# A change to a kernel

A Trainium2 kernel in Tile. Each change is traced through the code before it is run; then its result is given, and at the end why.

## The inputs

From the reference program:

~~~python
D_MODEL = 1024
BATCH = 1
SEQ = 2048
DEPTH = 1
EXPAND = 2
D_MIX = EXPAND * D_MODEL
D_CONV = D_MIX // 2
D_LRU = D_MIX - D_CONV
N_CONV_HEADS = 8
N_LRU_HEADS = 16
LRU_HEAD_DIM = D_LRU // N_LRU_HEADS
SHORT_CONV_WIDTH = 3
LRU_CONV_WIDTH = 4
RG_LRU_C = 8.0
RMS_EPS = 1e-6
IN_COLS = 4 * D_CONV + 2 * D_LRU
kernel_name = "hymba_shortconv_rglru_hybrid"
_drawn_inputs = setup_inputs
def setup_inputs(seed: int = 0) -> dict:
    key = jax.random.key(seed)
    ks = jax.random.split(key, 16)
    f32 = jnp.float32
    x = jax.random.normal(ks[0], (BATCH, SEQ, D_MODEL), f32)
    ln_g = 1.0 + 0.02 * jax.random.normal(ks[1], (D_MODEL,), f32)
    w_in = jax.random.normal(ks[2], (D_MODEL, IN_COLS), f32) * D_MODEL ** -0.5
    conv_w = jax.random.normal(ks[3], (SHORT_CONV_WIDTH, D_CONV), f32) * SHORT_CONV_WIDTH ** -0.5
    lru_conv_w = jax.random.normal(ks[4], (LRU_CONV_WIDTH, D_LRU), f32) * LRU_CONV_WIDTH ** -0.5
    lru_conv_b = 0.02 * jax.random.normal(ks[5], (D_LRU,), f32)
    w_a = jax.random.normal(ks[6], (N_LRU_HEADS, LRU_HEAD_DIM, LRU_HEAD_DIM), f32) * LRU_HEAD_DIM ** -0.5
    b_a = 0.02 * jax.random.normal(ks[7], (D_LRU,), f32)
    w_i = jax.random.normal(ks[8], (N_LRU_HEADS, LRU_HEAD_DIM, LRU_HEAD_DIM), f32) * LRU_HEAD_DIM ** -0.5
    b_i = 0.02 * jax.random.normal(ks[9], (D_LRU,), f32)
    a_init = jax.random.uniform(ks[10], (D_LRU,), f32, minval=0.9, maxval=0.999)
    lam = jnp.log(a_init) - jnp.log1p(-a_init)
    conv_out_g = 1.0 + 0.02 * jax.random.normal(ks[11], (D_CONV,), f32)
    lru_out_g = 1.0 + 0.02 * jax.random.normal(ks[12], (D_LRU,), f32)
    w_out = jax.random.normal(ks[13], (D_MIX, D_MODEL), f32) * D_MIX ** -0.5
    final_g = 1.0 + 0.02 * jax.random.normal(ks[14], (D_MODEL,), f32)
    return {"x": x, "ln_g": ln_g, "w_in": w_in, "conv_w": conv_w,
            "lru_conv_w": lru_conv_w, "lru_conv_b": lru_conv_b,
            "w_a": w_a, "b_a": b_a, "w_i": w_i, "b_i": b_i, "lam": lam,
            "conv_out_g": conv_out_g, "lru_out_g": lru_out_g,
            "w_out": w_out, "final_g": final_g}
def setup_inputs(seed=0):
    import zlib
    import numpy as np
    out = dict(_drawn_inputs(seed))
    spreads = {}
    factors = {'ln_g': 2.87,
     'b_a': 8.0,
     'b_i': 8.0,
     'conv_out_g': 32.34,
     'lru_out_g': 32.691,
     'final_g': 8.26,
     'lru_conv_b': 3.058}
    for name, (base, spread) in spreads.items():
        noise = np.random.default_rng([zlib.crc32(name.encode()), seed]).standard_normal(out[name].shape)
        drawn = base * np.exp(spread * noise) if base else spread * noise
        out[name] = __import__('jax').numpy.asarray(drawn.astype(out[name].dtype))
    for name, factor in factors.items():
        out[name] = (out[name] * factor).astype(out[name].dtype)
    return out
~~~

## The kernel

This version passes the check below. Parts that the changes do not touch are left out, as marked.

~~~python
from contextlib import ExitStack
import numpy as np
import concourse.bass as bass
import concourse.bacc as bacc
import concourse.tile as tile
from concourse import mybir
from concourse.bass_utils import run_bass_kernel_spmd
from concourse.masks import make_identity
from concourse._compat import with_exitstack
F32 = mybir.dt.float32
F32R = mybir.dt.float32r
AF = mybir.ActivationFunctionType
ALU = mybir.AluOpType
P = 128
D = 1024
S = 2048
C = 512
NC = S // C
NB = C // P
KT = D // P
# ... lines 21 to 28 left out
def hymba_kernel(ctx: ExitStack, tc: tile.TileContext, x, xt, w_in, par, lamc, w_gate, w_out, final_g, out):
    nc = tc.nc
    tp_ = ctx.enter_context(tc.tile_pool(name="tset", bufs=1))
    sp = ctx.enter_context(tc.tile_pool(name="sset", bufs=7))
    rawp = ctx.enter_context(tc.tile_pool(name="rawp", bufs=8))
    work = ctx.enter_context(tc.tile_pool(name="work", bufs=1))
# ... lines 35 to 37 left out
    pss = ctx.enter_context(tc.tile_pool(name="pss", bufs=2, space=bass.MemoryType.PSUM))
# ... lines 39 to 49 left out
        return work.tile([P, n], dt, tag=tag, bufs=bufs, name=name)
# ... lines 51 to 83 left out
    def make_klam():
        w = [small.tile([P, KT], F32, tag=f"kl{j}", name="kl") for j in range(4)]
        neg, s, s2, acc = w
        nc.vector.tensor_scalar(out=neg, in0=lam, scalar1=-1.0, scalar2=None, op0=ALU.mult)
# ... lines 88 to 90 left out
        return lambda: klam_rest(neg, s, s2, acc)
    def klam_rest(neg, s, s2, acc):
        nc.vector.tensor_scalar(out=acc, in0=s, scalar1=2.0, scalar2=None, op0=ALU.add)
        nc.vector.reciprocal(out=acc, in_=acc)
        nc.vector.tensor_tensor(out=s, in0=s, in1=acc, op=ALU.mult)
        nc.vector.tensor_tensor(out=s2, in0=s, in1=s, op=ALU.mult)
        nc.vector.tensor_scalar(out=acc, in0=s2, scalar1=1.0 / 15, scalar2=1.0 / 13,
                                op0=ALU.mult, op1=ALU.add)
        for k in (11, 9, 7, 5, 3):
            nc.vector.tensor_tensor(out=acc, in0=acc, in1=s2, op=ALU.mult)
            nc.vector.tensor_scalar(out=acc, in0=acc, scalar1=1.0 / k, scalar2=None, op0=ALU.add)
        nc.vector.tensor_tensor(out=acc, in0=acc, in1=s2, op=ALU.mult)
        nc.vector.tensor_tensor(out=acc, in0=acc, in1=s, op=ALU.mult)
        nc.vector.tensor_tensor(out=acc, in0=acc, in1=s, op=ALU.add)
        nc.vector.tensor_scalar(out=neg, in0=neg, scalar1=0.0, scalar2=None, op0=ALU.max)
        nc.vector.scalar_tensor_tensor(out=acc, in0=acc, scalar=2.0, in1=neg,
                                       op0=ALU.mult, op1=ALU.add)
        nc.vector.tensor_scalar(out=nklam, in0=acc, scalar1=4.0, scalar2=None, op0=ALU.mult)
        nc.vector.tensor_scalar(out=klam, in0=acc, scalar1=-8.0, scalar2=None, op0=ALU.mult)
    due = []
    work_on = [None]
    def at(slots, *fs):
        if slots == 0:
            for f in fs:
                f()
        else:
            due.append([slots, fs])
# ... lines 118 to 129 left out
    def low(v, hl, eng=None):
        tt(hl[1], v, hl[0].bitcast(F32), ALU.subtract, eng)
    held = [None]
    def defer(f):
        if held[0] is None:
            f()
        else:
            held[0].append(f)
    def release():
        fs, held[0] = held[0] or (), None
        for f in fs:
            f()
    def s_tile(dst, i):
        t = sp.tile([P, 2, C], F32R, tag="s", name="s")
        dst[i] = (t[:, 0, :], t[:, 1, :])
        return t
    def s_plan(n, r, dst):
        a11, a12, a21, a22 = r
        t, tiles = {}, {}
        def add(i):
            if i == 2:
                t[2] = aux("s1")
                tt(t[2], a21, a22, ALU.add)
            elif i == 1:
                t[1] = aux("s2")
                tt(t[1], t[2], a11, ALU.subtract)
            elif i == 3:
                tt(a21, a11, a21, ALU.subtract)
            else:
                tt(t[1], a12, t[1], ALU.subtract)
        def val(i):
            return {0: a11, 1: t.get(1), 2: t.get(2), 3: a21, 4: a12, 5: t.get(1), 6: a22}[i]
        def hi(i):
            tiles[i] = s_tile(dst, i)
            nc.scalar.copy(dst[i][0], val(i))
        def lo(i, eng=None):
# ... lines 166 to 172 stand in the diff
                lambda: (defer(lambda: hi(3)), lo(1)),
                lambda: (hi(2), lo(3), add(5)),
# ... lines 175 to 181 stand in the diff
    def s_loads(src, dst, order=ORDER, at_=ORDER):
        def one(i, q):
            tile_ = s_tile(dst, i)
            nc.sync.dma_start(tile_.bitcast(F32), src[q])
        return [lambda: None] + [lambda i=i, q=q: one(i, q) for i, q in zip(order, at_)]
    home = {i: i for i in range(7)}
    def t_tile(i, j):
        hi = tp_.tile([P, C], F32R, tag=f"th{home[i]}{j}", name="th")
        lo = tp_.tile([P, C], F32R, tag=f"tl{home[i]}{j}", name="tl")
        return hi, lo
    class TPrep:
        def __init__(self, j, r, dst):
            self.j, self.r, self.dst, self.t = j, r, dst, {}
        def val(self, i):
            b11, b12, b21, b22 = (self.r.get(n) for n in range(4))
            return {0: b11, 1: self.t.get(1), 2: self.t.get(2), 3: b12, 4: b21, 5: b22,
                    6: self.t.get(1)}[i]
        def hi(self, i, v=None):
            self.dst[i, self.j] = hl = t_tile(i, self.j)
            nc.scalar.copy(hl[0], self.val(i) if v is None else v)
        def lo(self, i, eng=None, v=None):
            low(self.val(i) if v is None else v, self.dst[i, self.j], eng)
    steps = [(kind, 0, k) for k in range(KT) for kind in "lab"]
    steps += [(kind, 1, k) for kind, k in zip("lablab", (0, 1, 1, 1, 0, 0))]
    steps += [(kind, 1, k) for k in range(2, KT) for kind in "lab"]
    steps += [("o", 0, m) for m in range(KT)]
    steps += [("o", 1, m) for m in (2, 3, 4, 5, 6, 7, 0, 1)]
    X_LATE = (0, 1)
    cols = {"l": (GLX, GLG), "a": (GC, GX), "b": (GB, GG)}
    def set_of(n):
        kind, h, _ = steps[n]
        return h + (2 if kind == "o" else 0)
    def opens(n):
        return n > 0 and set_of(n) != set_of(n - 1)
    def load_z(h, m, zr, wait):
        r = [piece("raw") for _ in range(4)]
        fs = []
        for i in range(2):
# ... lines 220 to 232 left out
            for q in range(2):
# ... lines 234 to 239 left out
                elif q == 1:
                    norms(z2, (1 - h) * KT, KT)
                zq = zq.rearrange("p (k t) -> p k t", k=NB)
                fs.append(lambda zz=zz, zq=zq: tt(zz, zz, zq, ALU.mult))
# ... lines 244 to 247 left out
    def load_s(n, d=2):
        kind, h, k = steps[n]
        if kind == "o":
            return load_z(h, k, True, d)[0]
        r = [piece("raw") for _ in range(4)]
        r[1], r[2] = r[2], r[1]
        for i in range(2):
            for q in range(2):
                nc.sync.dma_start(r[2 * i + q], w_in[cols[kind][i] + k, q])
        return r
# ... lines 258 to 274 left out
    def jobs():
        tjobs = [(t, j) for t in (2, 3) for j in range(NB)]
        for ph, m in ((0, 0), (0, 1), (1, 2), (1, 3)):
# ... lines 278 to 301 left out
            def more():
                if b:
# ... lines 304 to 307 left out
                    at(1, lambda: [nc.sync.dma_start(to[n], v) for n, v in enumerate((b22, b11, b12, b21))])
# ... lines 309 to 316 left out
            else:
                items = [(n, v, nothing) for n, v in enumerate((a12, a22, a11, a21))]
            for n, (i, v, after) in enumerate(items):
# ... lines 320 to 325 left out
                nc.scalar.copy(t[:, 0:C], v)
# ... lines 327 to 346 left out
    class Change:
# ... lines 348 to 356 left out
        def cut(self, todo):
            for i, j in todo:
                if (i, j) not in self.dst:
                    self.dst[i, j] = t_tile(i, j)
                nc.scalar.copy(self.dst[i, j][0], self.r[i, j])
            for i, j in todo:
                low(self.r[i, j], self.dst[i, j])
# ... lines 364 to 402 left out
        def of_w(self, q):
# ... lines 404 to 410 left out
            if q in (6, 7, 9, 15):
                self.place((3, 1, 2, 6)[(6, 7, 9, 15).index(q)])
# ... lines 413 to 415 left out
        def place(self, i):
            for j in range(NB):
                th, tl = self.dst[i, j] = t_tile(i, j)
                self.r[i, j] = tl.bitcast(F32)
                nc.sync.dma_start(self.r[i, j], td[self.t, j][(1, 2, 3, 6).index(i)])
# ... lines 421 to 426 left out
    def norm_rows(b):
# ... lines 428 to 430 left out
        nc.scalar.activation(out=junk, in_=x0[b], func=AF.Square, accum_out=ss)
        nc.scalar.activation(out=rs, in_=ss, func=AF.Sqrt, scale=1.0 / D, bias=eps)
        nc.vector.reciprocal(out=rs, in_=rs)
        nc.vector.tensor_scalar(out=x0[b], in0=x0[b], scalar1=rs, scalar2=0.0, op0=ALU.mult, op1=ALU.add)
# ... lines 435 to 438 left out
        for _ in range(n):
            nc.tensor.transpose(spun[0][:, 0:P], ident, ident)
    def turn(c, kt, dst, act):
        pool, tag = ((pss, "s"), (psu, "u"))[act]
        tp = pool.tile([P, C], F32, tag=tag, name="tp")
        for b in range(NB):
            nc.tensor.transpose(tp[:, b * P:(b + 1) * P], x0[c * NB + b][:, kt * P:(kt + 1) * P], ident)
        g = pt[:, LN_G + kt:LN_G + kt + 1]
        if act:
            nc.scalar.activation(out=dst, in_=tp, func=AF.Copy, scale=g)
        else:
            nc.vector.tensor_scalar(out=dst, in0=tp, scalar1=g, scalar2=None, op0=ALU.mult)
    def second_half():
        rs, rst = [small.tile([P, R], F32, tag=f"rs{n}", name="rs4") for n in range(2)]
        nc.vector.memset(rs, 1.0)
        def rows(c, b, ss):
            t = wt("hl", "xrow", bufs=HL)
            r0 = ((2 + c) * NB + b) * P
            nc.sync.dma_start(t, x[r0:r0 + P, :])
            at(3, lambda: nc.scalar.activation(out=t, in_=t, func=AF.Square, accum_out=ss[:, b:b + 1]))
        def root(c, ss):
            def store():
                for q in range(P // R):
                    nc.sync.dma_start(rsx[c][:, q * R:(q + 1) * R], rst[q * R:q * R + NB, :])
            nc.scalar.activation(out=rs[:, 0:NB], in_=ss, func=AF.Sqrt, scale=1.0 / D, bias=eps)
            at(1, lambda: nc.vector.reciprocal(out=rs[:, 0:NB], in_=rs[:, 0:NB]))
            at(1, lambda: nc.vector.transpose(rst, rs))
            at(3, store)
        def cols(c, kt):
            t2 = wt("hl", "xcol", bufs=HL)
            rb, t = t2[:, 0:C], t2[:, C:2 * C]
            nc.sync.dma_start(rb.rearrange("p (b q) -> p b q", b=NB),
                              rsx[c].rearrange("(o b) p -> o b p", o=1).broadcast_to((P, NB, P)))
            nc.sync.dma_start(t, xt[kt * P:(kt + 1) * P, (2 + c) * C:(3 + c) * C])
            at(3, lambda: nc.vector.scalar_tensor_tensor(
# ... lines 474 to 480 stand in the diff
                at(free.pop(0) - 7, lambda c=c, b=b: rows(c, b, ss[c]))
            at(free[0] - 6, lambda c=c: root(c, ss[c]))
        for c in range(2):
            for kt in range(KT):
                at(free.pop(1) - 7, lambda c=c, kt=kt: cols(c, kt))
    normed = [False, False]
    sums, summed = [None], [0]
    def head_norms(h):
        sm_ = sums[0]
        rt, = hl_tile("rt")
        rh, rl = rt[:, 0:C], rt[:, C:2 * C]
        d = 2 if h else 0
        at(6 + d, lambda: hl_done(1))
        v = {}
        def split():
            nc.scalar.copy(rh, sm_)
            tt(rl, sm_, rh.bitcast(F32), ALU.subtract)
        def add():
            v["ps"] = pss.tile([P, C], F32, tag="s", name="norm_ps")[:NR, 0:KT * R]
            parts = [(n, q) for n in range(2) for q in (rh, rl)]
            for m, (n, q) in enumerate(parts):
                nc.tensor.matmul(v["ps"], sel[n], q[:, (1 - n) * KT * R:(2 - n) * KT * R],
                                 start=m == 0, stop=m == 3)
        def root():
            v["rs"] = aux("hn")[:NR, 0:KT * R]
            nc.vector.transpose(v["rs"], v["ps"])
            nc.scalar.activation(out=v["rs"], in_=v["rs"], func=AF.Sqrt, scale=inv_hd, bias=eps[:NR])
        def store():
            for w in range(3):
                k0 = (w + 1) % 3 * KT
                for q in range(4):
                    p0 = w * R + q * 8
                    nc.sync.dma_start(
                        rsd[h].rearrange("i b k t -> (i b) k t")[:, k0:k0 + KT, q * R:(q + 1) * R],
                        v["rs"][p0:p0 + 8].rearrange("p (k r) -> p k r", k=KT))
# ... lines 516 to 531 left out
    def finish(d0, h, kt, y, sil, gain, to=None):
        z = sil if to is None else to
        def f1():
            nc.vector.scalar_tensor_tensor(out=z, in0=y, scalar=gain, in1=sil,
                                           op0=ALU.mult, op1=ALU.mult)
# ... lines 537 to 542 left out
        at(d0 + 2, lambda: nc.scalar.activation(out=y, in_=y, func=AF.Square))
        at(d0 + 3, lambda: head_sums(h, kt, y))
    def silu(g, late=0, eng=None):
# ... lines 546 to 550 left out
        at(4 + late, lambda: tt(g, g, sg[0], ALU.mult, eng or nc.gpsimd))
    def load_gate_w(k):
# ... lines 553 to 556 left out
        def part():
            nc.gpsimd.tensor_scalar(out=bh, in0=bd, scalar1=1.0, scalar2=0.0, op0=ALU.mult, op1=ALU.add)
            nc.gpsimd.tensor_tensor(out=bl, in0=bd, in1=bh.bitcast(F32), op=ALU.subtract)
        at(3, part)
# ... lines 561 to 563 left out
    def lru(h, k, late=0, early=0):
        o1 = wt("o1", "xl", n=N2 + 4)
# ... lines 566 to 568 left out
        else:
            nc.scalar.copy(o1[:, 0:4], hx[:, k, :])
# ... lines 571 to 576 left out
        def cj(j):
            nc.vector.scalar_tensor_tensor(out=v["u"], in0=o1[:, 1 + j:1 + j + N2], scalar=lw[j],
                                           in1=v["u"], op0=ALU.mult, op1=ALU.add)
        def keep():
            if h == 0:
                nc.scalar.copy(hx[:, k, :], o1[:, N2:N2 + 4])
        def sth():
            v["st"] = st = hl_tile("st", 2)
            at(6, lambda: hl_done(2))
            for j, hi in enumerate((LO, HI)):
                nc.scalar.copy(st[j][hi], v["u"][hi])
        def stl():
            st = v["st"]
            for i in range(2):
                sl = slice(i * C, (i + 1) * C)
                for j, (hi, lo) in enumerate(((LO, HI), (HI, LO))):
                    tt(st[j][lo, sl], v["u"][hi, sl], st[j][hi, sl].bitcast(F32), ALU.subtract)
        def gates(i):
# ... lines 595 to 598 left out
            for j in range(2):
                ps.append(pss.tile([P, C], F32, tag="s", name="gate"))
# ... lines 601 to 603 left out
        def sigs(i):
            sl = slice(i * C, (i + 1) * C)
            for j, (hi, lo) in enumerate(((LO, HI), (HI, LO))):
                for g_, src, bias in ((v["r"], hi, BA), (v["i"], lo, BI)):
                    nc.scalar.activation(out=g_[hi, sl], in_=v["ps"][j][src], func=AF.Sigmoid,
                                         bias=pt[src, bias + k:bias + k + 1])
        def s0():
            tt(v["u"], v["i"], v["u"], ALU.mult)
        def s1():
            v["T"] = wt("ig", "T", bufs=IG)
            nc.scalar.activation(out=v["T"], in_=v["r"], func=AF.Tanh, scale=nklam[:, k:k + 1])
        def s1b():
            nc.scalar.activation(out=v["r"], in_=v["r"], func=AF.Exp, scale=klam[:, k:k + 1])
        def s2():
            nc.scalar.activation(out=v["T"], in_=v["T"], func=AF.Sqrt)
        def s3():
            nc.vector.scalar_tensor_tensor(out=v["u"], in0=v["r"], scalar=1.0, in1=v["u"],
                                           op0=ALU.add, op1=ALU.mult)
        def s4():
            tt(v["u"], v["T"], v["u"], ALU.mult)
        def s5():
            r = v["r"]
            init = 0.0 if h == 0 else hl[:, k:k + 1]
            nc.vector.tensor_tensor_scan(out=r, data0=r, data1=v["u"], initial=init,
                                         op0=ALU.mult, op1=ALU.add)
# ... lines 629 to 634 left out
        def put(which, bank, other):
            dst = {11: o1[:, 4:4 + C], 12: o1[:, 4 + C:4 + N2], 21: g[:, 0:C], 22: g[:, C:N2]}[which]
            combine(dst, bank, other)
            if other is RAW:
                return
            if which == 12:
                at(1, c0)
                at(2, lambda: cj(1), lambda: cj(2), keep, gw)
                at(3, lambda: cj(3))
                for slots, *fs in ((5 - early, sth), (6 - early, stl), (8, lambda: gates(0)), (8, lambda: sigs(0)),
                                   (10, lambda: gates(1)), (11 - h - early, lambda: sigs(1)), (12, s1, s0),
                                   (13, s1b), (14, s2, s3), (15, s4), (16, s5), (17, out_)):
                    at(slots + late, *fs)
            if which == 21:
                silu(g, late, nc.vector if late or not h else None)
        return put
    RAW = "raw"
    def combine(dst, bank, other):
        if other is None or other is RAW:
            nc.scalar.copy(dst, bank)
        elif other is rsb.get(0):
            tt(dst, dst if bank is None else bank, other, ALU.mult)
# ... lines 657 to 660 left out
    def conv_a(h, k):
# ... lines 662 to 665 left out
        else:
            at(4, lambda: nc.scalar.copy(p[:, 2:4], hp[:, k, :]))
# ... lines 668 to 671 left out
        def mj(j):
            nc.vector.scalar_tensor_tensor(out=tcur["t"], in0=p[:, 2 + j:2 + j + N2], scalar=cw[j],
                                           in1=tcur["t"], op0=ALU.mult, op1=ALU.add)
        def keep():
            if h == 0:
                nc.scalar.copy(hp[:, k, :], p[:, 2 + N2:4 + N2])
        def put(which, bank, other):
            if which in (11, 12):
                combine(p[:, 4:4 + C] if which == 11 else p[:, 4 + C:4 + N2], bank, other)
            else:
                if which not in xx:
                    xx[which] = aux("xx")
                combine(xx[which], bank, other)
                if other is RAW:
                    return
            if which == 12:
                at(1, lambda: tt(p[:, 4 + C:4 + N2], p[:, 4 + C:4 + N2], xx[22], ALU.mult))
            if which == 21:
                tt(p[:, 4:4 + C], p[:, 4:4 + C], xx[21], ALU.mult)
                at(1, lambda: defer(m1))
                at(2, lambda: mj(1), lambda: mj(2), keep)
        return put
    def conv_b(h, k):
        g = wt("o2", "gb", bufs=O2)
        def put(which, bank, other):
            t = tcur["t"]
            if which == 11 and other is None:
                tt(t[:, 0:C], bank, t[:, 0:C], ALU.mult)
            elif which == 11:
                tt(other, bank, other, ALU.add)
                tt(t[:, 0:C], other, t[:, 0:C], ALU.mult)
            elif which == 12 and other is None:
                tt(t[:, C:N2], bank, t[:, C:N2], ALU.mult)
            elif which == 12:
                tt(other, bank, other, ALU.add)
                tt(t[:, C:N2], other, t[:, C:N2], ALU.mult)
            else:
                combine(g[:, 0:C] if which == 21 else g[:, C:N2], bank, other)
            if which == 21:
                silu(g, 0, None if h else nc.vector)
                finish(5 if h and k == KT - 1 else 6, h, k, t, g, pt[:, CG + k:CG + k + 1])
        return put
    fg = [None]
    sm_u2, sm_q1 = [None], [None]
    def outp(ph, m):
# ... lines 717 to 730 left out
        def rows(first, i):
            load(i)
            first.append(row(i))
        last = ph == 1 and m == 1
        if ph == 1 and m in X_LATE:
# ... lines 736 to 739 left out
            at(3 if last else 4, lambda: (add[0](), add.append(row(order[1]))))
            at(5 if last else 7, lambda: add[1]())
        elif ph == 1 or m not in X_LATE:
# ... lines 743 to 745 left out
        def fin(i):
# ... lines 747 to 756 left out
            def f1():
                nc.scalar.activation(out=xr[i], in_=ob[i], func=AF.Square, accum_out=rs)
                nc.scalar.activation(out=rs, in_=rs, func=AF.Sqrt, scale=1.0 / D, bias=eps)
            def f2():
                nc.vector.reciprocal(out=rs, in_=rs)
                nc.vector.scalar_tensor_tensor(out=ob[i], in0=ob[i], scalar=rs, in1=fg[0],
                                               op0=ALU.mult, op1=ALU.mult)
# ... lines 764 to 769 left out
        def put(which, bank, other):
            i, d = which // 10 - 1, which % 10 - 1
            combine(ob[i][:, d * C:(d + 1) * C], bank, other)
            if which == 12:
                fin(0)
            if which == 21:
                fin(1)
        half = [slice(d * C, (d + 1) * C) for d in range(2)]
        sq = [small.tile([P, 4], F32, tag="sq", bufs=2, name="sq") for _ in range(2)] if last else None
        def square(i, d, n):
            nc.scalar.activation(out=xr[i][:, half[d]], in_=ob[i][:, half[d]], func=AF.Square,
                                 accum_out=sq[i][:, n:n + 1])
        def bias(i):
            nc.vector.tensor_scalar(out=sq[i][:, 1:2], in0=sq[i][:, 0:1], scalar1=1.0 / D, scalar2=EPS,
                                    op0=ALU.mult, op1=ALU.add)
# ... lines 785 to 791 left out
        def scaled(i, d):
            nc.vector.scalar_tensor_tensor(out=ob[i][:, half[d]], in0=ob[i][:, half[d]], scalar=sq[i][:, 3:4],
                                           in1=fg[0][:, half[d]], op0=ALU.mult, op1=ALU.mult)
            store(i, d, nc.sync)
        def put_last(which, bank, other):
# ... lines 797 to 801 left out
                tt(xr[1][:, half[0]], xr[1][:, half[0]], sm_u2[0], ALU.add)
                tt(xr[0][:, half[0]], xr[0][:, half[0]], sm_q1[0], ALU.add)
            elif which == 11:
                square(0, 0, 0)
                bias(1)
                tt(ob[1][:, half[1]], ob[1][:, half[1]], fg[0][:, half[1]], ALU.mult)
            elif which == 12:
                square(0, 1, 2)
                bias(0)
                root(0)
                scaled(0, 0)
            else:
                square(1, 0, 2)
                scaled(0, 1)
                root(1)
                scaled(1, 0)
                nc.scalar.activation(out=ob[1][:, half[1]], in_=ob[1][:, half[1]], func=AF.Copy,
                                     scale=sq[1][:, 3:4])
                store(1, 1, nc.scalar)
        return put_last if last else put
    def mm(bank, S_, T_, i, j, start, stop, more=False, k=None):
        sh, sl = S_[i]
        th, tl = T_[i if k is None else k, j]
        js = slice(j * P, (j + 1) * P)
        for n, (a, b) in enumerate(((sh, th), (sh, tl), (sl, th))):
            nc.tensor.matmul(bank, a[:, js], b, start=start and n == 0, stop=stop and n == 2,
                             skip_group_check=more)
    def bank(s=False):
        if s:
            return pss.tile([P, C], F32, tag="s", name="bank")
        return psu.tile([P, C], F32, tag="u", name="bank")
    def sm(tag):
        return small.tile([P, C], F32, tag=tag, name=tag)
    N = len(steps)
    T = {}
# ... lines 837 to 842 stand in the diff
            kind, h, k = steps[n]
# ... lines 844 to 850 stand in the diff
                order = dict(order=BLOCKS, at_=range(4) if kind == "o" else BLOCKS)
            elif opens(n - 1):
                order = dict(order=AFTER, at_=AFTER)
            plan[n] = s_loads(src, Sn[n], **order) if src is not None else s_plan(n, load_s(n, d), Sn[n])
    def prep(n, s):
        if n < N:
            plan[n][s]()
    ENG = mybir.EngineType
    g = nc.gpsimd
    with tc.manual_schedule(engines={ENG.PE, ENG.Activation, ENG.DVE, ENG.Pool, ENG.SP}):
        spin(34)
        klam_late = make_klam()
        Wr = [[piece("raw") for _ in range(4)] for _ in range(2)]
        tr = [{} for _ in range(NB)]
        raw0 = [wt("hl", "traw", bufs=HL) for _ in range(NB)]
        for j in range(NB):
            for i in range(2):
                tr[j][2 * i] = raw0[j][:, i * C:(i + 1) * C]
        def get_w(m, i):
            half, q = divmod(i, 2)
            nc.sync.dma_start(Wr[m][i], w_in[cols[steps[m][0]][half] + steps[m][2], q])
        def get_x(kt):
            nc.sync.dma_start(tr[kt % NB][kt // NB * 2], xt[kt * P:(kt + 1) * P, 0:C])
        for f, *v in ((get_w, 0, 0), (get_x, 0), (get_w, 0, 2), (get_x, 1), (get_x, 2), (get_x, 3),
                      (get_w, 0, 1), (get_x, 4), (get_w, 0, 3), (get_x, 5), (get_x, 6), (get_x, 7),
                      (get_w, 1, 0), (get_w, 1, 2), (get_w, 1, 1), (get_w, 1, 3)):
            f(*v)
        for b in range(NB, 2 * NB):
            nc.sync.dma_start(x0[b], x[b * P:(b + 1) * P, :])
        xh = [[tp_.tile([P, C], F32, tag=f"{t}2{b}", name="xh") for t in ("th", "tl")] for b in range(NB)]
        for b in range(NB):
            for n in range(2):
                nc.sync.dma_start(xh[b][n], x[b * P:(b + 1) * P, n * C:(n + 1) * C])
        Sp = [{} for _ in range(PLAIN)]
        Tp = [TPrep(j, tr[j], T) for j in range(NB)]
        S0 = {}
        def s_hi(m, i, eng=None):
            if m == 1 and i == 3:
                Sp[m][i] = t_tile(1, 3)
            else:
                t = s_tile(Sp[m], i)
                if m == 0:
                    S0[i] = t
            if eng is None:
                nc.scalar.copy(Sp[m][i][0], Wr[m][i])
            else:
                eng.tensor_scalar(out=Sp[m][i][0], in0=Wr[m][i], scalar1=1.0, scalar2=None, op0=ALU.mult)
        def s_lo(m, i, eng=None):
            low(Wr[m][i], Sp[m][i], eng)
        def gain(kt):
            return pt[:, LN_G + kt:LN_G + kt + 1]
        def raw_hi(kt, eng=None):
            i, j = kt // NB * 4, kt % NB
            T[i, j] = t_tile(i, j)
            if eng is None:
                nc.scalar.activation(out=T[i, j][0], in_=tr[j][i // 2], func=AF.Copy, scale=gain(kt))
            else:
                eng.tensor_scalar(out=T[i, j][0], in0=tr[j][i // 2], scalar1=gain(kt), scalar2=None, op0=ALU.mult)
        def raw_lo(kt):
            i, j = kt // NB * 4, kt % NB
            nc.vector.scalar_tensor_tensor(out=T[i, j][1], in0=tr[j][i // 2], scalar=gain(kt),
                                           in1=T[i, j][0].bitcast(F32), op0=ALU.mult, op1=ALU.subtract)
        s_hi(0, 0, nc.vector)
        raw_hi(0, nc.vector)
        s_lo(0, 0)
        s_hi(0, 2)
        raw_lo(0)
        s_lo(0, 2)
        for kt in range(1, NB):
            raw_hi(kt)
            raw_lo(kt)
        s_hi(0, 1)
        s_lo(0, 1)
# ... lines 924 to 936 stand in the diff
            t = T[ts[part], j]
            order = ((a, 0, 0), (b, 0, 0), (a, 1, 0), (b, 1, 0), (a, 0, 1), (b, 0, 1)) if spread else (
                (a, 0, 0), (a, 0, 1), (a, 1, 0), (b, 0, 0), (b, 0, 1), (b, 1, 0))
            for n, ((bk, s), w, v) in enumerate(order):
                first = part == 0 and j == 0 and (n < 2 if spread else n % 3 == 0)
                last = part == 1 and j == NB - 1 and n % 3 == 2
                nc.tensor.matmul(bk, s[w][:, j * P:(j + 1) * P], t[v], start=first, stop=last,
                                 skip_group_check=True)
        raw = [[bank(), bank()] for _ in range(2)]
        for part in range(2):
            for j in range(NB):
                products(0, raw[0], part, j, (0, 4), j == 0)
        for b in range(NB, 2 * NB):
            norm_rows(b)
        lru0 = lru(0, 0)
        lru0(11, raw[0][0], RAW)
        lru0(21, raw[0][1], RAW)
        def second(j):
            for n, tag in ((1, "tl6"), (3, "th6")):
                tr[j][n] = tp_.tile([P, C], F32, tag=f"{tag}{j}", name="traw")
            for i in range(2):
                turn(1, j + i * NB, tr[j][2 * i + 1], i)
            B12 = T[3, j] = t_tile(3, j)
# ... lines 960 to 980 stand in the diff
        conv0 = conv_a(0, 0)
        conv0(21, raw[1][1], RAW)
        def roots():
            ps = pss.tile([P, C], F32, tag="s", name="rsb")
            for b in range(NB):
                nc.tensor.transpose(ps[:, b * P:(b + 1) * P], rs0[:, b:b + 1].broadcast_to((P, P)), ident)
            rsb[0] = sm("rr")
            nc.scalar.copy(rsb[0], ps)
        def scaled(j):
            for i in (0, 4):
                v = tr[j][i // 2]
# ... lines 992 to 1012 stand in the diff
        lru0(22, c22, None)
        lru0(12, c12, None)
        second_half()
        bits = []
        def bit(j):
            b11, b12, b21, b22 = (tr[j][n] for n in range(4))
            def copy(i, v):
                T[i, j] = t_tile(i, j)
                nc.scalar.copy(T[i, j][0], v)
            return [lambda: tt(b11, b12, b11, ALU.subtract),
                    lambda: (copy(2, b11), tt(b12, b22, b12, ALU.subtract)),
                    lambda: (tt(b22, b22, b11, ALU.subtract), low(b11, T[2, j])),
                    lambda: (copy(1, b22), last(j), low(b22, T[1, j]))]
        t6 = {}
        def last(j):
            t6[j] = aux("t6") if j == 3 else sm(("q1", "u2", "rr")[j])
            tt(t6[j], tr[j][2], tr[j][3], ALU.subtract)
        for j in range(NB):
            bits += bit(j)
        def do_bits(n):
            for f in bits[:n]:
                f()
            del bits[:n]
        def plain(m, order, after):
            cc = {}
            for s, which in enumerate(order):
                cc[which] = bank()
                aa, (ku, kl) = (0, 2)[which // 10 - 1], ((0, 4), (3, 5))[which % 10 - 1]
                for part in range(2):
                    tick()
                    after(2 * s + part)
                    for j in range(NB):
                        mm(cc[which], Sp[m], T, aa + part, j, part == 0 and j == 0,
                           part == 1 and j == NB - 1, k=(ku, kl)[part])
                yield which, cc[which]
        def after1(s):
            s_hi(2, (2, 3, 0, 1)[s])
            do_bits(2)
            s_lo(2, (2, 3, 0, 1)[s])
            if s == 2:
                conv0(11, raw[1][0], rsb[0])
                conv0(22, kept[22], None)
        kept = {}
        for which, b in plain(1, (22, 12), after1):
# ... lines 1057 to 1078 stand in the diff
            S_ = Sn[n]
            last = n + 1 == N
            new = not last and set_of(n + 1) != set_of(n)
            soon = n + 2 < N and set_of(n + 2) != set_of(n + 1)
            put = lru(h, k, 2) if opens(n) and kind == "l" else consumer[kind](h, k)
            if n == 3 * KT + 6:
                work_on[0] = jobs()
            if opens(n):
                cc = {}
                for s, (which, i, t) in enumerate(((12, 1, 5), (22, 3, 5), (11, 1, 4), (21, 3, 4),
                                                   (11, 0, 0), (12, 0, 7), (22, 2, 7), (21, 2, 0))):
                    tick()
                    change.slot(8 + s)
                    if s in (0, 3, 4, 6):
                        prep(n + 1, (3, 4, 5, 6)[(0, 3, 4, 6).index(s)])
                    first = which not in cc
                    if first:
                        cc[which] = bank()
                    for j in range(NB):
                        mm(cc[which], S_, T, i, j, first and j == 0, not first and j == NB - 1, k=t)
                    if not first:
                        put(which, cc[which], None)
                    if s == 4:
                        load_next(n + 2, 4)
                continue
            late = opens(n - 1)
            bk = {}
            slots = (0, 6) + ORDER[1:] if not late else AFTER
            if kind != "o" and n > 1 and opens(n - 2):
                slots = (0, 3, 1, 6, 2, 4, 5)
            for s in range(6 if late else 8 if new or last else 7):
                i = slots[s]
                place[0] = {"l": 0, "a": 7, "b": 14}.get(kind, 0) + s
                if i == 2 and slots[3] == 6:
                    held[0] = []
                tick()
# ... lines 1115 to 1121 left out
                if late:
                    if i != 1 or kind != "o":
                        change.slot(16 + s)
                    if s == 0:
                        prep(n, 7)
                elif n > 0 and opens(n - 2):
                    if s == 0:
                        prep(n, 5)
                        prep(n, 6)
                    elif s == 2:
                        prep(n, 7)
                elif s == 0:
                    held[0] = []
                    prep(n, 6)
                elif s == 2:
                    prep(n, 7)
                if new and s > 0:
                    if s in (1, 3, 4, 5):
                        prep(n + 1, (1, 3, 4, 5).index(s) + 1)
                    elif s > 5:
                        prep(n + 2, s - 5)
                elif s > 0:
                    if i == 2 and not late and held[0] is None or i == 1 and late:
                        held[0] = []
                    if i != 2 or kind != "o" or not late:
                        prep(n + 1, s - 1)
                if s == 3:
                    load_next(n + 2, 3 if late else 4)
                if i == 6 and not late and s < 4:
                    if pend is not None:
# ... lines 1152 to 1155 left out
                        for j in range(NB):
                            mm(B, S6, T, 6, j, alone and j == 0, j == NB - 1, not alone)
# ... lines 1158 to 1164 left out
                for j in range(NB):
                    mm(bk[b], S_, T, i, j, first and j == 0, j == NB - 1, not first)
                if i == 0:
                    q1 = sm_q1[0] = sm("q1")
                    nc.scalar.copy(q1, bk["A"])
                    release()
                elif i == 1:
                    u2 = sm_u2[0] = sm(("u2", "rr")[n % 2])
                    nc.scalar.copy(u2, bk["A"])
                    release()
                    if late and kind == "o":
                        change.slot(16 + s)
                elif i == 2:
                    rr = sm(("rr", "u2")[n % 2])
                    nc.scalar.copy(rr, bk["A"])
                    release()
                    put(22, bk["B"], rr)
                    if late:
                        put(12, bk["D"], rr)
                        if kind == "o":
                            prep(n + 1, s - 1)
                elif i == 4:
                    put(11, bk["C"], q1)
                elif i == 5 and not late:
                    put(12, bk["A"], None)
                elif i == 6:
                    put(21, bk["B"], u2)
            if new:
                T = T2
            elif not last:
                pend = (S_, bk["B"], put, u2)
# ... lines 1196 to 1201 left out
def kernel(**inputs):
# ... lines 1203 to 1212 left out
    host = {
        "x": a["x"].reshape(S, D),
        "xt": a["x"].reshape(S, D).T,
# ... lines 1216 to 1225 left out
    for name, v in host.items():
        v = np.ascontiguousarray(v)
        arrays[f"in_{name}_dram"] = v
        args.append(nc.dram_tensor(f"in_{name}_dram", v.shape, mybir.dt.from_np(v.dtype),
                                   kind="ExternalInput").ap())
    args.append(nc.dram_tensor("out_0_dram", (S, D), F32, kind="ExternalOutput").ap())
# ... lines 1232 to 1235 left out
~~~

## The check

Each version is built for the chip and then run in the instruction-level simulator with its race detector on. The run must end, and the outputs must be finite and agree with the reference within bounds. A version can fail by a data race, a semaphore race, a deadlock, NaN or inf, wrong values, a read of memory that it has not written, or a refusal by the build. The simulator fills memory that was never written with NaN and refuses most reads of bytes that still belong to an earlier tile. Tile gives a tile its slot at its first write; tiles of one tag take their slots in the order in which the code first writes them, while other ready work may be reordered; a deadlock over slots is found when the kernel is built.

## Change 1, to the kernel above

~~~diff
--- before.py
+++ after.py
@@ -166,7 +166,7 @@
             low(val(i), dst[i], eng)
             if PLAIN <= n < 3 * KT:
                 at(3 if eng else 2, lambda: nc.sync.dma_start(sd[n][i], tiles[i].bitcast(F32)))
-        g = nc.gpsimd if PLAIN < n < 3 * KT else None
+        g = nc.gpsimd if PLAIN + 6 < n < 3 * KT else None
         return [lambda: (add(2), add(1)),
                 lambda: (hi(0), lo(0, g), add(3)),
                 lambda: defer(lambda: hi(1)),
@@ -175,7 +175,7 @@
                 lambda: (hi(4), lo(4, g), lo(2)),
                 lambda: defer(lambda: hi(5)),
                 lambda: (hi(6), lo(6, g), lo(5))]
-    PLAIN = 3
+    PLAIN = 4
     ORDER = (0, 1, 3, 2, 4, 5, 6)
     AFTER = (0, 4, 5, 1, 3, 2, 6)
     BLOCKS = (1, 3, 0, 2)
@@ -474,7 +474,7 @@
                 out=t, in0=t, scalar=pt[:, LN_G + kt:LN_G + kt + 1], in1=rb,
                 op0=ALU.mult, op1=ALU.mult))
             at(5, lambda: nc.sync.dma_start(xnd[c][kt], t))
-        free = [21 * k + s - 2 for k in range(KT) for s in (2, 15, 17, 20) if 21 * k + s > 20]
+        free = [21 * k + s - 1 for k in range(KT) for s in (2, 15, 17, 20) if 21 * k + s > 20]
         ss = [small.tile([P, NB], F32, tag="ss4", bufs=2, name="ss4") for _ in range(2)]
         for c in range(2):
             for b in range(NB):
@@ -837,6 +837,8 @@
     Sn = {}
     plan = {}
     consumer = {"l": lru, "a": conv_a, "b": conv_b, "o": outp}
+    redone = [n for n, (kind, h, k) in enumerate(steps) if h == 1 and kind != "o" and
+              0 < 3 * k + "lab".index(kind) < PLAIN]
     def load_next(n, d=2):
         if n < N:
             Sn[n] = {}
@@ -844,7 +846,7 @@
             src = None
             if kind == "o":
                 src = so[h, k] if (h, k) in made else None
-            elif h == 1 and (k > 0 or kind == "l"):
+            elif h == 1 and n not in redone:
                 src = sd[3 * k + "lab".index(kind)]
             order = {}
             if opens(n):
@@ -924,13 +926,13 @@
         raw_hi(4)
         raw_lo(4)
         s_hi(0, 3)
-        s_lo(0, 3, g)
+        s_lo(0, 3)
         for kt in range(NB + 1, 2 * NB):
             raw_hi(kt)
             raw_lo(kt)
         for i in (0, 2, 1, 3):
             s_hi(1, i)
-            s_lo(1, i, g if i > 1 else None)
+            s_lo(1, i)
         klam_late()
         def products(m, cc, part, j, ts, spread=False):
             a, b = ((cc[n], Sp[m][2 * n + part]) for n in range(2))
@@ -960,21 +962,17 @@
             nc.scalar.copy(B12[0], tr[j][1])
             Tp[j].hi(5)
             low(tr[j][1], B12)
-            Tp[j].lo(5, g)
+            Tp[j].lo(5)
         for part in range(2):
             for j in range(NB):
-                if part == 1 and j == 2:
-                    second(0)
+                if part == 1 and j > 1:
+                    second(j - 2)
                 products(1, raw[1], part, j, (0, 4))
         rs0, rest = [small.tile([P, NB], F32, tag="ss4", bufs=2, name="ss0") for _ in range(2)]
         for b in range(NB):
             for n in range(2):
                 v, acc = xh[b][n], (rs0, rest)[n][:, b:b + 1]
-                if n:
-                    nc.vector.scalar_tensor_tensor(out=v, in0=v, scalar=1.0, in1=v, op0=ALU.mult, op1=ALU.mult,
-                                                   accum_out=acc)
-                else:
-                    nc.scalar.activation(out=v, in_=v, func=AF.Square, accum_out=acc)
+                nc.scalar.activation(out=v, in_=v, func=AF.Square, accum_out=acc)
         tt(rs0, rs0, rest, ALU.add)
         nc.scalar.activation(out=rs0, in_=rs0, func=AF.Sqrt, scale=1.0 / D, bias=eps)
         nc.vector.reciprocal(out=rs0, in_=rs0)
@@ -992,21 +990,29 @@
                 nc.vector.scalar_tensor_tensor(out=v, in0=v, scalar=gain(j + i), in1=rsb[0],
                                                op0=ALU.mult, op1=ALU.mult)
                 Tp[j].hi(i)
-                Tp[j].lo(i, g)
+        def scaled_lo(j):
+            for i in (0, 4):
+                Tp[j].lo(i)
         Wr.append(load_s(2))
         for i in range(4):
             nc.sync.dma_start(sd[0][i], S0[i].bitcast(F32))
         c12, c22 = bank(), bank()
         for j in range(NB):
-            if j + 1 < NB:
-                second(j + 1)
+            if j + 2 < NB:
+                second(j + 2)
             if j == 2:
                 roots()
                 lru0(11, None, rsb[0])
                 lru0(21, None, rsb[0])
-            if j >= 2:
-                scaled(2 * j - 4)
-                scaled(2 * j - 3)
+                scaled(0)
+                scaled(1)
+            if j == 3:
+                scaled_lo(0)
+                scaled(2)
+                scaled_lo(1)
+                scaled(3)
+                scaled_lo(2)
+                scaled_lo(3)
             for cc, n in ((c12, 0), (c22, 2)):
                 mm(cc, Sp[0], T, n, j, j == 0, False, k=3)
                 mm(cc, Sp[0], T, n + 1, j, False, j == NB - 1, k=5)
@@ -1057,22 +1063,40 @@
             kept[which] = b
         conv0(12, kept[12], None)
         conv0(21, None, rsb[0])
-        load_next(3)
+        Wr.append(load_s(3))
         def after2(s):
-            do_bits(2)
-            if s in (1, 2, 3, 4, 6, 7):
-                prep(3, (0, 1, 2, 3, 0, 4, 5)[s - 1])
-            if s >= 4:
-                j = s - 4
-                for i, v in ((3, tr[j][1]), (6, t6[j])):
-                    T[i, j] = t_tile(i, j)
-                    nc.scalar.copy(T[i, j][0], v)
-                for i, v in ((3, tr[j][1]), (6, t6[j])):
-                    low(v, T[i, j])
+            if s % 2 == 0:
+                s_hi(3, (2, 3, 0, 1)[s // 2])
+            do_bits(1)
+            if s % 2 == 0:
+                s_lo(3, (2, 3, 0, 1)[s // 2])
+            if s > 5:
+                for j in (2 * s - 12, 2 * s - 11):
+                    T[6, j] = t_tile(6, j)
+                    nc.scalar.copy(T[6, j][0], t6[j])
+                    low(t6[j], T[6, j])
         put = conv_b(0, 0)
         for which, b in plain(2, (22, 12, 11, 21), after2):
             put(which, b, None)
         load_next(4)
+        def after3(s):
+            if s in (1, 2, 3, 4, 6, 7):
+                prep(4, (0, 1, 2, 3, 0, 4, 5)[s - 1])
+            if s >= 6:
+                js = (2 * s - 12, 2 * s - 11)
+                for j in js:
+                    T[3, j] = t_tile(3, j)
+                    nc.scalar.copy(T[3, j][0], tr[j][1])
+                for j in js:
+                    low(tr[j][1], T[3, j])
+        put = lru(0, 1)
+        for which, b in plain(3, (11, 12, 22, 21), after3):
+            if which == 12:
+                kept[0] = b
+            else:
+                put(which, b, None)
+        put(12, kept[0], None)
+        load_next(5)
         pend = None
         for n in range(PLAIN, N):
             kind, h, k = steps[n]
~~~

### Trace

1. Hunks in order.
 - `g = nc.gpsimd if PLAIN + 6 < n < 3 * KT`: changes the engine of low parts in `s_plan`.
 - `PLAIN = 4`: step 3, `("l", 0, 1)`, becomes a plain step; this touches `Sp`, `sd` and the main loop start.
 - `free`: each slot is one later.
 - `redone`, and `elif h == 1 and n not in redone`: choose between `sd` and `load_s`.
 - `s_lo(0, 3)`, `s_lo(1, i)`, `Tp[j].lo(5)`: Pool to the default engine.
 - `second(j - 2)`, `second(j + 2)`: columns 1 to 3 built earlier; tags `th6{j}`, `tl6{j}`, `th3{j}`, `tl3{j}`, th5/tl5.
 - The squares of `xh`: all on `nc.scalar`.
 - `scaled` is split into `scaled` and `scaled_lo`, tags th0/th4 and tl0/tl4.
 - `Wr.append(load_s(3))`; `after2` casts `Sp[3]`, spreads the bits, and writes only `T[6, j]`; `T[3, j]` moves to a new `after3` beneath a new `plain(3, ...)`; `put(12, ...)` is late; `load_next(5)` is added.

2. Does `PLAIN = 4` leave any `sd` slice read without a writer? The save condition is `PLAIN <= n < 3 * KT`, so `sd[3]` is no longer saved. The condition `0 < 3 * k + index < 4` gives indices 1, 2, 3: (a,0), (b,0), (l,1) of half 1. Those take `load_s`. `sd[0]` is stored separately from `S0`. All of 0 and 4..23 have writers. This closes with `n not in redone`.

3. Are the pieces of step 3 in the right order? `load_s` puts `w_in[cols[kind][i] + k, q]` in `r[2 * i + q]`; `get_w` uses `divmod(i, 2)` the same way. `Sp[3]` exists by `Sp = [{} for _ in range(PLAIN)]`. In `after2`, s = 0, 2, 4, 6 cast indices 2, 3, 0, 1. All four precede `plain(3)`.

4. Slots of tag "s", 7 of them. `Sp[0]` writes four, `Sp[1]` three, and `Sp[1][3]` lives in `t_tile(1, 3)`. `Sp[2]` reuses the four of `Sp[0]`, last read by the c12/c22 products and the `sd[0]` stores. `Sp[3]` (2, 3, 0) takes the three of `Sp[1]`, finished after `plain(1)`; `Sp[3][1]`, at s = 6, takes the slot of `Sp[2][2]`, read only by output 22 (s 0 and 1). No cycle here.

5. Columns. In the part loop j = 2 calls `second(0)`, j = 3 `second(1)`; the later loop calls `second(2)` at j = 0 and `second(3)` at j = 1. The products at j read `T[3, j]` and `T[5, j]`, always built. At j = 2 `roots()` writes `rsb[0]` before `scaled(0)`. `scaled_lo(j)` always comes after `scaled(j)`: order at j = 3 is lo0, s2, lo1, s3, lo2, lo3. The subtraction reads `self.dst[i, j]` set by `hi`. Closed. The Square with `accum_out` on ScalarE writes `rest` columns 0..3, all before `tt(rs0, rs0, rest, ALU.add)`.

6. Bits. There are 16. `after1` takes 2 for each of s = 0..3, so 8 (j = 0, 1). `after2` takes one for each of 8 slots, so j = 2 at s 0..3 and j = 3 at s 4..7. `t6[3]` is computed by `last(3)` in the last bit at s = 7, before the `for j in (2, 3)` of that slot. `sm("rr")` for `t6[2]`, at s = 3, comes after `conv0(21, None, rsb[0])`, the last read of `rsb`. Closed.

7. Is `T[3, j]` intact for `plain(3)`? Column 2 outputs use k = (3, 5). The order (11, 12, 22, 21) puts them at slots 2..5, and `after3` replaces `T[3, j]` at slots 6 and 7. The matmuls of slots 6 and 7 read T[0], T[4]. The order is sound, and explains why the copies moved.

8. What do those moved copies read? `nc.scalar.copy(T[3, j][0], tr[j][1])` and `low(tr[j][1], T[3, j])`. Where does `tr[j][1]` live? `for n, tag in ((1, "tl6"), (3, "th6")): tr[j][n] = tp_.tile([P, C], F32, tag=f"{tag}{j}", ...)`, so in tag `tl6{j}`, in a pool with `bufs=1`.

9. Who else writes tag `tl6{j}`? `t_tile(6, j)` gives `lo` the tag `tl{home[6]}{j}`, with `home = {i: i ...}`, so `tl6{j}`. The new `after2` at s = 6 runs for j = 0, 1: `T[6, j] = t_tile(6, j)`, a copy into the hi tile (`th6{j}`), then `low(t6[j], T[6, j])`, which first writes the lo tile. At s = 7 the same for j = 2, 3.

10. Hi half: the old tenant of `th6{j}` is `tr[j][3]`. Its last reads are in `last(j)` and `low(b22, T[1, j])`; for j = 3 both are issued by `do_bits(1)` at s = 7, before the copy. That half closes.

11. Lo half: the old tenant `tr[j][1]` is read at slots 6 and 7 of `plain(3)`, after the whole of `plain(2)`. In the old code the loop for each j issued `low(tr[j][1], T[3, j])` before `low(t6[j], T[6, j])`, so the old tenant was finished first. Now the new tenant's first write precedes both remaining reads.

12. Result for j = 0. With one slot the write by `low(t6[0], T[6, 0])` must wait for the release of `tr[0][1]`, which waits on all its accessors, including `low(tr[0][1], T[3, 0])`. `low` with no engine goes through `tt`, the same engine for both calls. The body runs in `tc.manual_schedule` with DVE and Activation listed, so that engine's later subtract stands behind the blocked one. The blocked instruction waits on a successor in its own queue.

13. Could some other order free it? That would need the later subtract hoisted past the blocked one; it also waits for `T[3, 0]`'s slot, thus for the `plain(3)` matmuls, whose `Sp[3][1]` low cast is issued just before. Manual scheduling keeps the written order. Could the write instead clobber the live data? No: a tile takes its slot only when the old one is released.

14. Remaining: `lru(0, 1)` holds the bank of output 12 while 22 and 21 are made, three live "u" banks; earlier code holds four `raw` banks plus c12 and c22 in part. The late `put(12, kept[0], None)` follows puts 11, 22, 21, so `o1` is complete when its chain starts. `free` only moves slots.

15. Forecast: indices, weight order and sources are consistent, but the first write of `T[6, 0]` lo claims the single slot of `tl60` while `tr[0][1]` still has readers later in the order. That cycle exists on every schedule keeping the written order and would be found at the build, before any value is computed.

Verdict before the run: it deadlocks (chance of passing: 4 in 100).

### Result

The version deadlocked.

~~~text
DeadlockException: Deadlock detected!
Tile p_1209 (needed by I-1270, InstMemset from kernel.py::665) is waiting for a slot of tag 'o1' of pool 'work' (bufs=1); all of that tag's slots are held by xl_1033.
Tile tl_976 (needed by I-978, InstTensorTensor from kernel.py::129) is waiting for a slot of tag 'tl60' of pool 'tset' (bufs=1); all of that tag's slots are held by traw_475.
If the tiles on a line above must be live at the same time, raise bufs= for their tag or give some of them another tag.
  line 1256, in kernel: with tile.TileContext(nc) as tc:
~~~

## Trying a fix

Steps 9, 11 and 12 found this fault: `tl_976`, first written by I-978 through `low(t6[0], T[6, 0])` in `after2`, waits for the one slot of `tl60`, held by `traw_475`, which is `tr[0][1]`. The line for `p_1209` and `xl_1033` on `o1` is likely its consequence.

~~~diff
--- before.py
+++ after.py
@@ -1071,9 +1071,4 @@
             if s % 2 == 0:
                 s_lo(3, (2, 3, 0, 1)[s // 2])
-            if s > 5:
-                for j in (2 * s - 12, 2 * s - 11):
-                    T[6, j] = t_tile(6, j)
-                    nc.scalar.copy(T[6, j][0], t6[j])
-                    low(t6[j], T[6, j])
         put = conv_b(0, 0)
         for which, b in plain(2, (22, 12, 11, 21), after2):
@@ -1090,4 +1085,8 @@
                 for j in js:
                     low(tr[j][1], T[3, j])
+                for j in js:
+                    T[6, j] = t_tile(6, j)
+                    nc.scalar.copy(T[6, j][0], t6[j])
+                    low(t6[j], T[6, j])
         put = lru(0, 1)
         for which, b in plain(3, (11, 12, 22, 21), after3):
~~~

Each `low(tr[j][1], T[3, j])` now precedes the first write to `tl6{j}`, and `T[6, j]` is first needed at step 5, `s == 1`. The new risk is `t6[3]`, which keeps its `aux` tile through `plain(3)` beside `s1` and `s2`; the passing kernel held the same three together. The tiles `q1`, `u2` and `rr` are reused only in the main loop. Slots around the newly redone step 27 rest partly on left-out lines. Chance of passing: 77 in 100.

The patched version passed the check.

The pass confirms the cause and that the `o1` wait followed from the `tl6` cycle; the patched version was not run on a chip. The patch cures the fault and leaves the rest of the change alone. It gives up the cut of `T[6, j]` during `plain(2)`. The copies into `th6{j}` could have stayed in `after2`, since only the low half conflicts. The doubt about step 27 rested on left-out lines.

## Why change 1 failed

A tag with one slot takes its tiles in the order in which their first writes are written, so no read of the old tile may stand behind the new tile's first write, either in its engine's order or through a dependence. The rule comes from Tile's slot allocation and from `bufs=1` on pool `tset`. Before the change, the loop for each j in `after2` cut `T[3, j]` ahead of `T[6, j]`, in the same slot.

On a chip. The build stops while the instructions are being ordered, so no program exists and nothing reaches a chip.

The trace in hindsight. The forecast before the run was right. Steps 8, 9, 11 and 12 decided it, with step 11 giving the reversed order.

Step 4 is false in "`Sp[2][2]`, read only by output 22 (s 0 and 1)". Output 21 also has `aa` = 2, so it reads `Sp[2][2]` at s = 6, after `after2(6)` has written `Sp[3][1]`. The tag still has room, because `Sp[2][0]` is last read at s = 4 by output 11.

Step 12 takes the default engine of `tt`, and step 14 the bank count, from left-out lines. The patched version settles the doubts about tag "s", the banks, the late `put(12, kept[0], None)` and the longer life of `t6[3]`, which now lasts until the last slot of `plain(3)`.

To carry over. When a change delays the last reads of a tile in a `bufs=1` tag, list every later tile given that tag, under whatever name, and check that none of those reads stands behind its first write, in an engine's order or through a dependence. Writing the reads first is the simple way to ensure this.
